# A change to a kernel

A Trainium2 kernel in Tile. Each change is traced through the code before it is run; then its result is given, and at the end why.

## The inputs

From the reference program:

~~~python
D_MODEL = 2048
BATCH = 1
SEQ = 256
DEPTH = 1
PLE_DIM = 256
MIX_WIDTH = D_MODEL
HG_KEY = 128
HG_VAL = 128
HG_WIDTH = MIX_WIDTH // 2
HG_HEADS = HG_WIDTH // HG_KEY
ATT_HEAD_DIM = 128
ATT_WIDTH = MIX_WIDTH - HG_WIDTH
ATT_HEADS = ATT_WIDTH // ATT_HEAD_DIM
DILATED_BRANCHES = ((128, 1), (512, 4), (2048, 16))
ATT_BLOCK = 128
CHUNK = 64
D_FF = 5632
CONV_WIDTH = 3
EPS = 1e-6
IN_SIZES = (HG_WIDTH, HG_WIDTH, HG_WIDTH, HG_WIDTH, ATT_WIDTH, ATT_WIDTH, ATT_WIDTH)
IN_COLS = sum(IN_SIZES)
Q_BLOCK = 128
MIX_WIDTH_2 = D_MODEL
DIFF_HEADS = 4
DIFF_QK_DIM = 128
DIFF_V_DIM = 2 * DIFF_QK_DIM
DIFF_WIDTH = DIFF_HEADS * DIFF_V_DIM
GMLP_CHUNK = 128
GMLP_GROUPS = 8
GMLP_GROUP_DIM = 128
GMLP_WIDTH = GMLP_GROUPS * GMLP_GROUP_DIM
IN_DIM = 3 * DIFF_HEADS * 2 * DIFF_QK_DIM // 2 * 2 // 2 * 1 + 0
IN_DIM = 2 * (DIFF_HEADS * 2 * DIFF_QK_DIM) + DIFF_WIDTH + 2 * GMLP_WIDTH
NUM_BUCKETS = 32
MAX_DISTANCE = 128
FFN_HIDDEN = ((8 * D_MODEL // 3 + 255) // 256) * 256
def setup_inputs(seed=0):
    out = dict(first_inputs(seed))
    for name, value in second_inputs(seed + 1).items():
        if name != "x":
            out[name + "_2"] = value
    return out
def setup_inputs(seed=0):
    import zlib
    import numpy as np
    out = dict(_drawn_inputs(seed))
    spreads = {}
    factors = {'conv_b': 2.922,
     'ffn_norm_g_2': 2.906,
     'lambda_q1_2': 5.532,
     'lambda_k2_2': 64.0,
     'subln_g_2': 3.622,
     'gmlp_ln_g_2': 5.632,
     'gmlp_ln_b_2': 23.254,
     'gmlp_b_2': 4.703}
    for name, (base, spread) in spreads.items():
        noise = np.random.default_rng([zlib.crc32(name.encode()), seed]).standard_normal(out[name].shape)
        drawn = base * np.exp(spread * noise) if base else spread * noise
        out[name] = __import__('jax').numpy.asarray(drawn.astype(out[name].dtype))
    for name, factor in factors.items():
        out[name] = (out[name] * factor).astype(out[name].dtype)
    return out
~~~

## The kernel

This version passes the check below. Parts that the changes do not touch are left out, as marked.

~~~python
import math
from contextlib import ExitStack
import numpy as np
import concourse.bass as bass
import concourse.tile as tile
from concourse import mybir
F32 = mybir.dt.float32
F32R = mybir.dt.float32r
AF = mybir.ActivationFunctionType
ALU = mybir.AluOpType
AX = mybir.AxisListType
PSUM = bass.MemoryType.PSUM
DRAM = bass.MemoryType.DRAM
P = 128
T = 256
D = 2048
KT = D // P
FF = 5632
FT = FF // P
EPS = 1e-6
NEG = -1e30
LOWF = 2.0 ** -60
LAM0 = 0.8 - 0.6 * math.exp(-0.3 * 0)
_CST = [("ln_mix_pre", 16), ("ln_mix_post", 16), ("ln_ffn_pre", 16), ("ln_ffn_post", 16),
        ("hgrn_norm", 8), ("attn_norm_g_2", 16), ("ffn_norm_g_2", 16), ("final_norm_g_2", 16),
        ("subln_g_2", 2), ("conv_b", 88), ("conv_w0", 88), ("conv_w1", 88), ("conv_w2", 88),
        ("lambda_q1_2", 1), ("lambda_k1_2", 1), ("lambda_q2_2", 1), ("lambda_k2_2", 1)]
_OFF = {}
_n = 0
for _name, _c in _CST:
    _OFF[_name] = _n
    _n += _c
NCST = _n
LEVELS_A = (64, 32, 16)
LEVELS_B = (8, 4, 2, 1)
class Unit:
    def __init__(self, src, pe, pre=None, post=None):
        self.src, self.pe, self.pre, self.post = src, pe, pre, post
class Kernel:
    LS = 3
    def __init__(self, ctx, tc, a, out, dbg=None, stop_after=None):
        self.ctx, self.tc, self.nc, self.a, self.out = ctx, tc, tc.nc, a, out
        self.dbg = dbg
        self.stop_after = stop_after
        self.units = []
        self.tasks = []
        self.flags = set()
        self.open = {}
        self.held = 0
        self.fsq = []
    def push(self, name, **kw):
        kw.setdefault("bufs", 1)
        cm = self.tc.tile_pool(name=name, reuse_waits="tile", **kw)
        pool = cm.__enter__()
        self.open[name] = (cm, pool)
        return pool
    def pop(self, name):
        cm, _ = self.open.pop(name)
        cm.__exit__(None, None, None)
    def spawn(self, gen, every=1, phase=0):
        self.tasks.append([gen, every, phase])
    def tick(self):
        for t in list(self.tasks):
            if t[0].gi_running or t not in self.tasks:
                continue
            if t[2] > 0:
                t[2] -= 1
                continue
            t[2] = t[1] - 1
            try:
                next(t[0])
            except StopIteration:
                self.tasks.remove(t)
    def flush(self):
        while any(not t[0].gi_running for t in self.tasks):
            self.tick()
    def rest(self, n):
        for _ in range(n):
            yield 0
    def until(self, flag):
        while flag not in self.flags:
            yield 0
    def setup(self):
        nc, a = self.nc, self.a
        self.cp = self.push("const")
        self.wp = self.push("weights")
        self.bp = self.push("acts")
        self.pm = self.push("psm", space=PSUM, bufs=2)
        self.psd = self.push("pss", space=PSUM, bufs=4)
        self.dp = self.push("dram", space=DRAM)
        self.buf = []
        for i in range(2):
            h = self.bp.tile([P, KT, T], F32R, name=f"bh{i}", tag=f"bh{i}")
            l = self.bp.tile([P, KT, T], F32R, name=f"bl{i}", tag=f"bl{i}")
            self.buf.append((h, l))
        self.cst = self.cp.tile([P, NCST], F32, name="cst", tag="cst")
        self.ident = self.cp.tile([P, P], F32, name="ident", tag="ident")
        self.ones = self.cp.tile([P, P], F32, name="ones", tag="ones")
        self.eps = self.cp.tile([P, 1], F32, name="eps", tag="eps")
        nc.gpsimd.memset(self.ones, 1.0)
        nc.gpsimd.memset(self.eps, EPS)
        nc.scalar.dma_start(out=self.cst[:, :KT], in_=a["cst"][:, :KT])
    def c(self, name, i):
        o = _OFF[name] + i
        return self.cst[:, o:o + 1]
    def small(self, shape, name, dt=F32, bufs=1, tag=None):
        return self.cp.tile(shape, dt, name=name, tag=tag or name, bufs=bufs)
    def side(self, name, n=512, count=1):
        while self.held + count > 4:
            yield 0
        self.held += count
        if count == 1:
            return self.psd.tile([P, 512], F32, name=name, tag="s")[:, :n]
        return [self.psd.tile([P, 512], F32, name=f"{name}{i}", tag="s")[:, :n] for i in range(count)]
    def done(self, count=1):
        self.held -= count
    def load(self, i):
        if i >= len(self.units):
            return
        u = self.units[i]
        u.raw = self.wp.tile([P, 1024], F32, name=f"raw{i}", tag="raw", bufs=3)
        self.nc.sync.dma_start(out=u.raw, in_=u.src)
    def split(self, i):
        if i >= len(self.units):
            return
        nc, u = self.nc, self.units[i]
        u.hi = self.wp.tile([P, 2, 512], F32R, name=f"whi{i}", tag="whi", bufs=4)
        u.lo = self.wp.tile([P, 2, 512], F32R, name=f"wlo{i}", tag="wlo", bufs=4)
        hf = u.hi.rearrange("p a b -> p (a b)")
        lf = u.lo.rearrange("p a b -> p (a b)")
        nc.scalar.copy(out=hf, in_=u.raw)
        nc.vector.tensor_tensor(out=lf, in0=u.raw, in1=hf.bitcast(F32), op=ALU.subtract)
    def run(self):
        n = len(self.units)
        LS = self.LS
        self.start()
        for i in range(LS + 2):
            self.first(i)
            self.load(i)
        for i in range(LS):
            self.first(i, True)
            self.split(i)
        for i in range(n):
            u = self.units[i]
            self.load(i + LS + 2)
            self.first(i + LS + 2)
            self.first(i + LS, True)
            self.split(i + LS)
            if u.pre:
                u.pre()
            u.pe(u.hi, u.lo)
            u.raw = u.hi = u.lo = None
            if u.post:
                u.post()
            self.tick()
        self.flush()
    def mm(self, out, lhsT, rhs, start, stop):
        self.nc.tensor.matmul(out, lhsT, rhs, start=start, stop=stop, skip_group_check=True)
    def group(self, name, w, g, form, acts, kus, epilogue, first=None, part=(True, True), hold=None, tail=None):
        st = hold if hold is not None else {}
        nk = len(kus)
        def mk(j, ku):
            def pe(hi, lo):
                if "ps" not in st:
                    st["ps"] = self.pm.tile([P, 1024], F32, name=f"ps_{name}_{g}", tag="m")
                ps = st["ps"]
                fst = part[0] and j == 0
                lst = part[1] and j == nk - 1
                if tail:
                    if j == 0:
                        self.held += 2
                        st["pc"] = [ps[:, 0:512]] + [self.psd.tile([P, 512], F32, name=f"tl{i}", tag="s")[:, :T]
                                                     for i in range(2)]
                    late = j >= nk - 2
                    kept = st.setdefault("kept", [])
                    kept.append((ku, hi, lo))
                    for i, (piece, ns) in enumerate(zip(st["pc"], ((0, 1), (2,), (3,)))):
                        if j == nk - 2 and i:
                            break
                        for ku_, hi_, lo_ in kept if i and late else kept[-1:]:
                            for q_, n in enumerate(ns):
                                for b in range(2):
                                    ah, al = acts(2 * ku_ + b)
                                    for q, (w_, m_) in enumerate(((hi_, ah), (hi_, al), (lo_, ah))):
                                        self.mm(piece[:, q_ * T:(q_ + 1) * T], w_[:, b, n * P:(n + 1) * P], m_,
                                                j == 0 and q_ + b + q == 0,
                                                ku_ == kus[-1] and b == 1 and q == 2)
                        if j == nk - 1:
                            tail(i, piece)
                    if j < nk - 2:
                        kept.clear()
                elif form == "B":
                    order = [(n, b) for n in range(4) for b in range(2)]
                    if first:
                        order = [(n, b) for b in range(2) for n in range(4)]
                    seen = set()
                    for n, b in order:
                        ah, al = acts(2 * ku + b)
                        for q, (w_, m_) in enumerate(((hi, ah), (hi, al), (lo, ah))):
                            bank = n // 2
                            s = fst and bank not in seen
                            seen.add(bank)
                            self.mm(ps[:, n * T:(n + 1) * T], w_[:, b, n * P:(n + 1) * P], m_,
                                    s, lst and b == 1 and q == 2)
                else:
                    order = [(t, b) for t in range(2) for b in range(2)]
                    if first:
                        order = [(t, b) for b in range(2) for t in range(2)]
                    seen = set()
                    for t, b in order:
                        ah, al = acts(2 * ku + b)
                        for q, (w_, m_) in enumerate(((hi, ah), (hi, al), (lo, ah))):
                            s = fst and t not in seen
                            seen.add(t)
                            self.mm(ps[:, t * 512:(t + 1) * 512], m_[:, t * P:(t + 1) * P], w_[:, b, :],
                                    s, lst and b == 1 and q == 2)
            def post():
                ps = st.pop("ps")
                r = epilogue(ps)
                if r is not None and next(r, self) is not self:
                    self.spawn(r, phase=1)
            self.units.append(Unit(self.a[w][g, ku], pe, None,
                                   post if part[1] and j == nk - 1 else None))
        for j, ku in enumerate(kus):
            mk(j, ku)
    def rstd(self, ss, n, name, out=None):
        nc = self.nc
        if out is None:
            out = self.small([P, n], name)
        nc.scalar.activation(out=out, in_=ss, func=AF.Ln, scale=1.0 / D, bias=self.eps)
        nc.scalar.activation(out=out, in_=out, func=AF.Exp, scale=-0.5)
        return out
    def scaled(self, ps, dst, rbc, nb=2):
        for b in range(nb):
            yield self.nc.vector.tensor_tensor(
                out=dst[:, 2 * b:2 * b + 2, :],
                in0=ps[:, b * 512:(b + 1) * 512].rearrange("p (a t) -> p a t", a=2),
                in1=rbc.unsqueeze(1).to_broadcast([P, 2, T]), op=ALU.mult)
    def pair(self, hi, lo, src, scale=None):
        self.part_hi(hi, src, scale)
        self.part_lo(lo, hi, src, scale)
    def part_hi(self, hi, src, scale=None):
        if scale is None:
            self.nc.scalar.copy(out=hi, in_=src)
        else:
            self.nc.scalar.activation(out=hi, in_=src, func=AF.Copy, scale=scale)
    def part_lo(self, lo, hi, src, scale=None):
        if scale is None:
            self.nc.vector.tensor_tensor(out=lo, in0=src, in1=hi.bitcast(F32), op=ALU.subtract)
        else:
            self.nc.vector.scalar_tensor_tensor(out=lo, in0=src, scalar=scale, in1=hi.bitcast(F32),
                                                op0=ALU.mult, op1=ALU.subtract)
    def pair_stages(self, out, gain):
        def parts(c):
            if gain:
                return [(slice(k, k + 1), self.c(gain, k)) for k in (2 * c, 2 * c + 1)]
            return [(slice(2 * c, 2 * c + 2), None)]
        def hi(c):
            for k, g in parts(c):
                self.part_hi(out[0][:, k, :], self.h[:, k, :], g)
        def lo(c):
            for k, g in parts(c):
                self.part_lo(out[1][:, k, :], out[0][:, k, :], self.h[:, k, :], g)
        return hi, lo
    def start(self):
        nc, a = self.nc, self.a
        p1 = self.p1 = self.push("p1")
        self.xc = {}
        self.acc = self.p1.tile([P, 2, T], F32, name="acc", tag="sm", bufs=2)
        nc.gpsimd.memset(self.acc, 0.0)
        warm = self.psd.tile([P, 512], F32, name="warm", tag="s")
# ... lines 272 to 274 left out
        self.kL = p1.tile([P, 1152], F32R, name="kL", tag="kL")
        self.kM = p1.tile([P, 8, P], F32, name="kM", tag="kM")
        self.kAB = p1.tile([P, 384], F32, name="kAB", tag="kAB")
# ... lines 278 to 281 left out
        self.spawn(self.lower_bound(), phase=1)
    def constants(self):
        nc, a = self.nc, self.a
        kl32 = self.p1.tile([P, 1152], F32, name="kl32", tag="v")
        nc.gpsimd.dma_start(out=self.cst[:, KT:], in_=a["cst"][:, KT:])
        nc.gpsimd.dma_start(out=self.ident, in_=a["kI"])
        yield 0
        nc.gpsimd.dma_start(out=kl32, in_=a["kL"])
        yield 0
        nc.gpsimd.dma_start(out=self.kM, in_=a["kM"])
        nc.gpsimd.dma_start(out=self.kAB, in_=a["kAB"])
        yield from self.rest(4)
        for c in (0, 384, 768):
            self.nc.scalar.copy(out=self.kL[:, c:c + 384], in_=kl32[:, c:c + 384])
            yield 0
    def first(self, c, go=False):
        if c >= 8:
            return
        nc, p1 = self.nc, self.p1
        if not go:
            xc = p1.tile([P, 2, T], F32, name=f"x{c}", tag="e", bufs=4)
            self.xc[c] = xc
            nc.sync.dma_start(out=xc, in_=self.a["xT"][:, 2 * c:2 * c + 2, :])
            return
        bh, bl = self.buf[0]
        xc = self.xc.pop(c)
        for j in range(2):
            k = 2 * c + j
            self.pair(bh[:, k, :], bl[:, k, :], xc[:, j, :], self.c("ln_mix_pre", k))
        sq = p1.tile([P, 2, T], F32, name=f"xsq{c}", tag="zq", bufs=4)
        nc.gpsimd.tensor_tensor(out=sq, in0=xc, in1=xc, op=ALU.mult)
        nc.gpsimd.tensor_tensor(out=self.acc, in0=self.acc, in1=sq, op=ALU.add)
    def sumsq_bc(self, parts, name):
        ss = yield from self.side(name, T)
        for i, p_ in enumerate(parts):
            self.mm(ss, self.ones, p_, i == 0, i == len(parts) - 1)
        return ss
    def sumsq_col(self, parts, name):
        ss = yield from self.side(name, 2)
        for t in range(2):
            for i, p_ in enumerate(parts):
                self.mm(ss[:, t:t + 1], p_[:, t * P:(t + 1) * P], self.ones[:, 0:1],
                        t == 0 and i == 0, i == len(parts) - 1)
        return ss
    def stats1(self):
        parts = [self.acc[:, j, :] for j in range(2)]
        ss = yield from self.sumsq_bc(parts, "ss1")
        sc = yield from self.sumsq_col(parts, "ss1c")
        self.acc = None
        yield 0
        self.rstd(ss, T, "rbc", self.rbc)
        self.rstd(sc, 2, "rcol", self.rcol)
        self.done(2)
        self.flags.add("r1")
    def lower_bound(self):
        nc, a = self.nc, self.a
        p1 = self.p1
        lg = p1.tile([8, P], F32, name="lg", tag="s2", bufs=3)
        e = p1.tile([8, P], F32, name="lge", tag="s2", bufs=3)
        nc.gpsimd.dma_start(out=lg, in_=a["lbl"])
        yield from self.rest(4)
        nc.gpsimd.tensor_tensor(out=e, in0=lg, in1=lg, op=ALU.subtract)
        yield 0
        nc.scalar.activation(out=e, in_=e, func=AF.Exp)
        yield 0
        r = lg
        nc.vector.reciprocal(out=r, in_=e)
        yield 0
        nc.gpsimd.tensor_tensor(out=e, in0=e, in1=r, op=ALU.mult)
        nc.gpsimd.tensor_tensor(out=e, in0=e, in1=e, op=ALU.subtract)
        scr = self.dp.tile([8, P], F32, name="lbscr", tag="lbscr")
        nc.gpsimd.dma_start(out=scr, in_=e)
        yield 0
        self.lb = p1.tile([P, 2, 1024], F32, name="lb", tag="att")
        src = bass.AP(scr.tensor, scr.offset, [[0, P], [1, 1024]])
        nc.gpsimd.dma_start(out=self.lb[:, 0, :], in_=src)
        nc.gpsimd.tensor_scalar(out=self.lb[:, 1, :], in0=self.lb[:, 0, :], scalar1=-1.0, scalar2=1.0,
                                op0=ALU.mult, op1=ALU.add)
        self.flags.add("lb")
    def phase1(self):
        self.t1 = {}
        acts = lambda k: (self.buf[0][0][:, k, :], self.buf[0][1][:, k, :])
        kus = range(8)
        G = lambda nm, g, form, ep, **k: self.group("w_in", "w_in", g, form, acts, kus, ep, **k)
        def tl(nm, tag=None):
            if nm not in self.t1:
                self.t1[nm] = self.p1.tile([P, 2048], F32, name=nm, tag=tag or nm)
            return self.t1[nm]
        def ep_f(i):
            def ep(ps):
                nc = self.nc
                yield from self.until("r1")
                yield from self.until("lb")
                f = tl("f").rearrange("p (t k) -> p t k", t=2)
                c0 = i * 512
                for t in range(2):
                    s = self.p1.tile([P, 512], F32, name=f"sg{i}{t}", tag="sm", bufs=2)
                    nc.scalar.activation(out=s, in_=ps[:, t * 512:(t + 1) * 512], func=AF.Sigmoid,
                                         scale=self.rcol[:, t:t + 1])
                    nc.gpsimd.tensor_tensor(out=s, in0=s, in1=self.lb[:, 1, c0:c0 + 512], op=ALU.mult)
                    nc.gpsimd.tensor_tensor(out=f[:, t, c0:c0 + 512], in0=s, in1=self.lb[:, 0, c0:c0 + 512],
                                            op=ALU.add)
                    yield 0
                if i == 1:
                    self.spawn(self.logs())
            return ep
        def ep_silu(nm, i):
            def ep(ps):
                nc = self.nc
                if nm == "q":
                    q = tl(nm).rearrange("p (h t) -> p h t", h=8)[:, 4 * i:4 * i + 4, :]
                    yield from self.until("logs")
                else:
                    q = self.p1.tile([P, 4, T], F32, name=f"g{i}", tag="att")
                for b, _ in enumerate(self.scaled(ps, q, self.rbc)):
                    nc.scalar.activation(out=q[:, 2 * b:2 * b + 2, :], in_=q[:, 2 * b:2 * b + 2, :], func=AF.Silu)
                    if nm == "g":
                        for j in range(2):
                            h = 4 * i + 2 * b + j
                            self.pair(self.buf[1][0][:, h, :], self.buf[1][1][:, h, :], q[:, 2 * b + j, :],
                                      self.c("hgrn_norm", h))
                    yield 0
                self.flags.add(f"{nm}{i}")
                if nm == "g" and i == 1:
                    self.nc.scalar.preload_act_table_set("natural_log_exp_and_others")
                    for h in range(8):
                        self.spawn(self.hgrn_head(h), phase=1 + 7 * h)
            return ep
        def ep_tok(nm, i):
            def ep(ps):
                nc = self.nc
                if nm == "v":
                    v = tl("v").rearrange("p (t k) -> p t k", t=2)[:, :, i * 512:(i + 1) * 512]
                else:
                    v = self.t1["av"] = self.t1["att"][:, 2].rearrange("p (t k) -> p t k", t=2)
                for t in range(2):
                    nc.scalar.activation(out=v[:, t, :], in_=ps[:, t * 512:(t + 1) * 512], func=AF.Copy,
                                         scale=self.rcol[:, t:t + 1])
                self.flags.add(f"{nm}{i}")
            return ep
        def ep_att(nm, i):
            def ep(ps):
                if nm == "aq":
                    if i:
                        yield from self.until("att0")
                    self.t1["att"] = self.p1.tile([P, 3, 1024], F32, name=f"att{i}", tag="att")
                z = self.t1[nm] = self.t1["att"][:, 0 if nm == "aq" else 1].rearrange("p (h t) -> p h t", h=4)
                for _ in self.scaled(ps, z, self.rbc):
                    pass
                self.flags.add(f"{nm}{i}")
                if nm == "ak":
                    for j in range(4):
                        self.spawn(self.att_head(i, j), phase=1 + 2 * j)
                yield 0
            return ep
        G("f", 2, "A", ep_f(0), first=True)
        G("f", 3, "A", ep_f(1))
        G("q", 0, "B", ep_silu("q", 0))
        G("q", 1, "B", ep_silu("q", 1))
        G("g", 6, "B", ep_silu("g", 0))
        G("g", 7, "B", ep_silu("g", 1))
        G("v", 4, "A", ep_tok("v", 0))
        G("v", 5, "A", ep_tok("v", 1))
        for i in range(2):
            G("aq", 8 + i, "B", ep_att("aq", i))
            G("ak", 10 + i, "B", ep_att("ak", i))
            G("av", 12 + i, "A", ep_tok("av", i))
    def logs(self):
        nc, p1 = self.nc, self.p1
        f = self.t1["f"].rearrange("p (t k) -> p t k", t=2)
        kT = self.t1["k"] = p1.tile([P, 2048], F32, name="k", tag="k")
        for j in range(4):
            pt = yield from self.side(f"ft{j}")
            for i in range(4):
                h, t = 2 * j + i // 2, i % 2
                nc.tensor.transpose(pt[:, i * P:(i + 1) * P], f[:, t, h * P:(h + 1) * P], self.ident)
            nc.scalar.activation(out=kT[:, j * 512:(j + 1) * 512], in_=pt, func=AF.Identity, scale=-1.0,
                                 bias=self.ones[:, 0:1])
            self.done()
            if j % 2:
                for t in range(2):
                    fs = f[:, t, (j // 2) * 512:(j // 2 + 1) * 512]
                    w = p1.tile([P, 512], F32, name=f"lw{j}{t}", tag="sm", bufs=2)
                    nc.vector.tensor_scalar(out=w, in0=fs, scalar1=LOWF, scalar2=1.0 / LOWF, op0=ALU.min,
                                            op1=ALU.mult)
                    nc.vector.tensor_scalar(out=fs, in0=fs, scalar1=LOWF, scalar2=None, op0=ALU.max)
                    nc.scalar.activation(out=w, in_=w, func=AF.Ln)
                    nc.scalar.activation(out=fs, in_=fs, func=AF.Ln)
                    nc.gpsimd.tensor_tensor(out=fs, in0=fs, in1=w, op=ALU.add)
                    yield 0
            else:
                yield 0
        self.flags.add("logs")
    def hgrn_head(self, h):
        nc, p1 = self.nc, self.p1
        hs = slice(h * P, (h + 1) * P)
        lf = self.t1["f"].rearrange("p (t k) -> p t k", t=2)[:, :, hs]
        qT = self.t1["q"].rearrange("p (h t) -> p h t", h=8)[:, h, :]
        kT = self.t1["k"].rearrange("p (h t) -> p h t", h=8)[:, h, :]
        lh = p1.tile([P, 2, P], F32R, name=f"lh{h}", tag="lh", bufs=2)
        ll = p1.tile([P, 2, P], F32R, name=f"ll{h}", tag="ll", bufs=2)
        self.part_hi(lh, lf)
        yield 0
        self.part_lo(ll, lh, lf)
        yield 0
        es, zqs, s_ = [None] * 2, [None] * 2, [None] * 2
        zk128 = p1.tile([P, P], F32, name=f"zx{h}", tag="zx", bufs=2)
        ts = [slice(t * P, (t + 1) * P) for t in range(2)]
        def decay(t):
            es[t] = []
            for b in range(2):
                c0 = 640 if b else (128 if t else 0)
                pd = yield from self.side(f"d{h}{t}{b}")
                self.mm(pd, lh[:, t, :], self.kL[:, c0:c0 + 512], True, False)
                self.mm(pd, ll[:, t, :], self.kL[:, c0:c0 + 512], False, True)
                e = p1.tile([P, 4, P], F32, name=f"e{h}{t}{b}", tag="e", bufs=4)
                nc.scalar.activation(out=e.rearrange("p a t -> p (a t)"), in_=pd, func=AF.Exp)
                self.done()
                es[t].append(e)
        def sides(t):
            q4 = qT[:, ts[t]].unsqueeze(1).to_broadcast([P, 4, P])
            k4 = kT[:, ts[t]].unsqueeze(1).to_broadcast([P, 4, P])
            zqs[t] = []
            for b in range(2):
                e = es[t][b]
                zq = p1.tile([P, 4, P], F32, name=f"zq{h}{t}{b}", tag="zq", bufs=4)
                nc.vector.tensor_tensor(out=zq, in0=e, in1=q4, op=ALU.mult)
                nc.gpsimd.tensor_tensor(out=e, in0=e, in1=k4, op=ALU.mult)
                zqs[t].append(zq)
            if t == 0:
                nc.gpsimd.tensor_copy(out=zk128, in_=es[0][0][:, 0, :])
        def scores(t):
            out = yield from self.side(f"sc{h}{t}", count=2)
            for b in range(2):
                zk, zq = es[t][b], zqs[t][b]
                sc = out[b]
                if b == 0:
                    o = 0 if t else 1
                    for i in range(3):
                        self.mm(sc[:, i * P:(i + 1) * P], zk[:, o + i, :], zq[:, o + i, :], i == 0, True)
                    self.mm(sc[:, 384:512], kT[:, ts[t]], qT[:, ts[t]], False, True)
                else:
                    for i in range(4):
                        self.mm(sc[:, i * P:(i + 1) * P], zk[:, i, :], zq[:, i, :], i == 0, True)
            return out
        def mask(t, sc):
            s_[t] = p1.tile([P, P], F32, name=f"s{h}{t}", tag="st", bufs=4)
            s2 = p1.tile([P, P], F32, name=f"s2{h}{t}", tag="s2", bufs=3)
            for b in range(2):
                m = p1.tile([P, 4, P], F32, name=f"m{h}{t}{b}", tag="sm", bufs=2)
                nc.vector.tensor_tensor(out=m, in0=sc[b].rearrange("p (a t) -> p a t", a=4),
                                        in1=self.kM[:, 4 * b:4 * b + 4, :], op=ALU.mult)
                nc.vector.tensor_reduce(out=(s_[t], s2)[b], in_=m.rearrange("p a t -> p t a"), op=ALU.add, axis=AX.X)
                self.done()
                if b == 0:
                    yield 0
            nc.gpsimd.tensor_tensor(out=s_[t], in0=s_[t], in1=s2, op=ALU.add)
        yield from decay(0)
        yield 0
        sides(0)
        yield 0
        yield from decay(1)
        yield 0
        sc = yield from scores(0)
        sides(1)
        yield 0
        yield from mask(0, sc)
        sc = yield from scores(1)
        sx = yield from self.side(f"sx{h}", P)
        self.mm(sx, zk128, zqs[1][0][:, 3, :], True, True)
        sxs = p1.tile([P, P], F32, name=f"sxs{h}", tag="s2", bufs=3)
        nc.scalar.copy(out=sxs, in_=sx)
        self.done()
        yield 0
        yield from mask(1, sc)
        yield 0
        mh, ml = self.buf[1][0][:, h, :], self.buf[1][1][:, h, :]
        o = p1.tile([P, T], F32, name=f"oo{h}", tag="oo", bufs=2)
        nc.gpsimd.tensor_tensor(out=o, in0=mh.bitcast(F32), in1=ml.bitcast(F32), op=ALU.add)
        yield from self.until(f"v{h // 4}")
        v = self.t1["v"].rearrange("p (t k) -> p t k", t=2)
        ot = yield from self.side(f"o{h}", T)
        self.mm(ot[:, 0:P], v[:, 0, hs], s_[0], True, True)
        self.mm(ot[:, P:T], v[:, 0, hs], sxs, False, False)
        self.mm(ot[:, P:T], v[:, 1, hs], s_[1], False, True)
        yield 0
        sq = p1.tile([P, T], F32, name=f"osq{h}", tag="osq", bufs=2)
        nc.scalar.activation(out=sq, in_=ot, func=AF.Square)
        nc.vector.tensor_tensor(out=o, in0=ot, in1=o, op=ALU.mult)
        self.done()
        yield 0
        ss = yield from self.sumsq_bc([sq], f"oss{h}")
        yield 0
        nc.scalar.activation(out=sq, in_=ss, func=AF.Ln, scale=1.0 / P, bias=self.eps)
        self.done()
        nc.scalar.activation(out=sq, in_=sq, func=AF.Exp, scale=-0.5)
        nc.gpsimd.tensor_tensor(out=o, in0=o, in1=sq, op=ALU.mult)
        yield 0
        self.part_hi(mh, o)
        yield 0
        self.part_lo(ml, mh, o)
        self.flags.add(f"mix{h}")
    def att_head(self, i, j):
        nc, p1 = self.nc, self.p1
        aq, ak = self.t1["aq"], self.t1["ak"]
        hs = slice(j * P, (j + 1) * P)
        ps = yield from self.side(f"as{i}{j}", 384)
        self.mm(ps[:, 0:P], aq[:, j, 0:P], ak[:, j, 0:P], True, True)
        self.mm(ps[:, P:384], aq[:, j, P:T], ak[:, j, :], False, True)
        yield 0
        cs = (slice(0, P), slice(P, 384))
        lg = p1.tile([P, 384], F32, name=f"alg{i}{j}", tag="alg", bufs=2)
        mx = p1.tile([P, 4], F32, name=f"amx{i}{j}", tag="amx", bufs=2)
        nc.vector.scalar_tensor_tensor(out=lg, in0=ps, scalar=P ** -0.5, in1=self.kAB, op0=ALU.mult, op1=ALU.add)
        self.done()
        for t in range(2):
            nc.vector.tensor_reduce(out=mx[:, t:t + 1], in_=lg[:, cs[t]], op=ALU.max, axis=AX.X)
        nc.vector.tensor_scalar(out=mx[:, 0:2], in0=mx[:, 0:2], scalar1=-1.0, scalar2=None, op0=ALU.mult)
        yield 0
        for t in range(2):
            nc.scalar.activation(out=lg[:, cs[t]], in_=lg[:, cs[t]], func=AF.Exp, bias=mx[:, t:t + 1],
                                 accum_out=mx[:, 2 + t:3 + t])
        yield 0
        nc.vector.reciprocal(out=mx[:, 2:4], in_=mx[:, 2:4])
        for t in range(2):
            nc.gpsimd.tensor_scalar(out=lg[:, cs[t]], in0=lg[:, cs[t]], scalar1=mx[:, 2 + t:3 + t], scalar2=None,
                                    op0=ALU.mult)
        yield 0
        yield 0
        pt = yield from self.side(f"apt{i}{j}", 384)
        for b in range(3):
            nc.tensor.transpose(pt[:, b * P:(b + 1) * P], lg[:, b * P:(b + 1) * P], self.ident)
        yield 0
        pT = p1.tile([P, 384], F32, name=f"apT{i}{j}", tag="apT", bufs=4)
        nc.scalar.copy(out=pT, in_=pt)
        self.done()
        yield 0
        yield from self.until(f"av{i}")
        av = self.t1["av"]
        ot = yield from self.side(f"ao{i}{j}", T)
        self.mm(ot[:, 0:P], av[:, 0, hs], pT[:, 0:P], True, True)
        self.mm(ot[:, P:T], av[:, 0, hs], pT[:, P:2 * P], False, False)
        self.mm(ot[:, P:T], av[:, 1, hs], pT[:, 2 * P:384], False, True)
        if j == 3:
            self.flags.add(f"att{i}")
        yield 0
        k = 8 + 4 * i + j
        self.part_hi(self.buf[1][0][:, k, :], ot)
        yield 0
        self.part_lo(self.buf[1][1][:, k, :], self.buf[1][0][:, k, :], ot)
        self.done()
        self.flags.add(f"mix{k}")
    def enter2(self):
        self.flush()
        self.pop("p1")
        nc = self.nc
        hp = self.hp = self.push("res")
        self.h = hp.tile([P, KT, T], F32, name="h", tag="h")
        nc.gpsimd.dma_start(out=self.h, in_=self.a["xT"])
        self.ple("p2T")
    def ple(self, name):
        raw = self.hp.tile([P, 2, T], F32, name=f"{name}r", tag="sq", bufs=2)
        self.nc.gpsimd.dma_start(out=raw, in_=self.a[name])
        self.ph, self.pl = (t[:, KT - 2:, :] for t in self.buf[0])
        self.pair(self.ph, self.pl, raw)
    def new_acc(self, name):
        self.acc = self.hp.tile([P, 2, T], F32, name=name, tag="acc")
        self.nc.gpsimd.memset(self.acc, 0.0)
    def add_sq(self, src, psum=False):
        sq = self.hp.tile([P, 2, T], F32, name="sq", tag="sq", bufs=2)
        self.nc.scalar.activation(out=sq, in_=src, func=AF.Square)
        self.nc.gpsimd.tensor_tensor(out=self.acc, in0=self.acc, in1=sq, op=ALU.add)
    def wait(self, flag):
        while flag not in self.flags:
            self.tick()
    def stats(self, flag, col=False):
        parts = [self.acc[:, j, :] for j in range(2)]
        ss = yield from self.sumsq_bc(parts, "ss")
        sc = (yield from self.sumsq_col(parts, "ssc")) if col else None
        yield 0
        self.rstd(ss, T, "rbc", self.rbc)
        if col:
            self.rstd(sc, 2, "rcol", self.rcol)
        self.done(2 if col else 1)
        self.flags.add(flag)
    def post_norm(self, name, out, gain, nxt):
        sqs = []
        def ep(g):
            def f(ps):
                nc = self.nc
                if g == 0:
                    self.yp = self.push(f"y{name}", side="right")
                    self.y = self.yp.tile([P, KT, T], F32, name=f"y{name}", tag="y")
                    self.new_acc(f"acc{name}")
                for b in range(2):
                    sq = self.hp.tile([P, 2, T], F32, name=f"ysq{g}{b}", tag="sq", bufs=2)
                    nc.scalar.activation(out=sq.rearrange("p a t -> p (a t)"), in_=ps[:, b * 512:(b + 1) * 512],
                                         func=AF.Square)
                    if g < 3:
                        nc.gpsimd.tensor_tensor(out=self.acc, in0=self.acc, in1=sq, op=ALU.add)
                    else:
                        sqs.append(sq)
                    for j in range(2):
                        k = 4 * g + 2 * b + j
                        nc.vector.tensor_scalar(out=self.y[:, k, :], in0=ps[:, (2 * b + j) * T:(2 * b + j + 1) * T],
                                                scalar1=self.c(name, k), scalar2=None, op0=ALU.mult)
                    if g < 3:
                        yield 0
                if g == 3:
                    self.spawn(self.post_finish(name, sqs, out, gain, nxt), phase=1)
            return f
        return ep
    def post_finish(self, name, sqs, out, gain, nxt):
        nc = self.nc
        ss = yield from self.sumsq_bc([self.acc[:, j, :] for j in range(2)]
                                      + [q[:, j, :] for q in sqs for j in range(2)], f"ss{name}")
        sqs.clear()
        rb = self.yp.tile([P, T], F32, name=f"rb{name}", tag="rb")
        nc.scalar.preload_act_table_set("natural_log_exp_and_others")
        self.rstd(ss, T, "rb", rb)
        self.done()
        if gain:
            self.new_acc(f"acn{name}")
        r2 = rb.unsqueeze(1).to_broadcast([P, 2, T])
        yield 0
        def mult(c):
            cs = slice(2 * c, 2 * c + 2)
            nc.gpsimd.tensor_tensor(out=self.y[:, cs, :], in0=self.y[:, cs, :], in1=r2, op=ALU.mult)
        def add(c):
            cs = slice(2 * c, 2 * c + 2)
            nc.vector.tensor_tensor(out=self.h[:, cs, :], in0=self.h[:, cs, :], in1=self.y[:, cs, :], op=ALU.add)
# ... lines 713 to 728 left out
    def phase2(self):
        b1 = self.buf[1]
        def acts(k):
            assert f"mix{k}" in self.flags, k
            return b1[0][:, k, :], b1[1][:, k, :]
        ep = self.post_norm("ln_mix_post", self.buf[0], "ln_ffn_pre", lambda: self.stats("r3"))
        A, B = [0, 1, 2, 4, 5], [3, 6, 7]
        def ep0(ps):
            self.enter2()
            return ep(0)(ps)
# ... lines 739 to 745 left out
        self.plu = self.dp.tile([4, P, 1024], F32, name="plu", tag="plu")
        def ep_pl(g):
            def f(ps):
                t = self.yp.tile([P, 2, 512], F32, name=f"plu{g}", tag="plu", bufs=2)
                for b in range(2):
                    self.nc.scalar.copy(out=t[:, b, :], in_=ps[:, b * 512:(b + 1) * 512])
                yield 0
                self.nc.sync.dma_start(out=self.plu[g], in_=t.rearrange("p a t -> p (a t)"))
            return f
# ... lines 755 to 757 left out
    def hid(self, k):
        if k < KT:
            return tuple(t[:, k, :] for t in self.hid0)
        return tuple(t[:, k - KT, :] for t in self.hid1)
    def hid_pair(self, j, src):
        t = self.hid0 if 2 * j < KT else self.hid1
        k = 2 * j if 2 * j < KT else 2 * j - KT
        self.pair(t[0][:, k:k + 2, :], t[1][:, k:k + 2, :], src)
    def new_hid(self, name, b):
        self.hid0 = self.buf[b]
        hq = self.push(name)
        self.hid1 = tuple(hq.tile([P, FT - KT, T], F32R, name=f"{name}{x}", tag=x) for x in "hl")
    def phase3(self):
        b0 = self.buf[0]
        acts = lambda k: (b0[0][:, k, :], b0[1][:, k, :])
        def ep(j):
            def f(ps):
                nc = self.nc
                if j == 0:
# ... lines 777 to 780 left out
                    for i in range(2):
                        z = self.zp.tile([P, 4, T + 2], F32, name=f"z{i}", tag=f"z{i}")
# ... lines 783 to 788 left out
                cv = self.zp.tile([P, 4, T], F32, name=f"cv{j}", tag="cv", bufs=2)
# ... lines 790 to 805 left out
    def phase4(self):
        ep = self.post_norm("ln_ffn_post", self.buf[0], None, None)
        def ep0(ps):
            self.flush()
            self.pop("conv")
            self.ple("pT")
            return ep(0)(ps)
        for g in range(4):
            self.group("w_down", "w_down", g, "B", self.hid, range(FT // 2), ep(g) if g else ep0)
        def ep_pe(g):
            def f(ps):
                if g == 0:
                    self.pop("hid")
                    self.early6()
                    pp = self.gp = self.push("pe")
                    self.pe = pp.tile([P, KT, T], F32, name="pe", tag="pe")
                pe = self.pe[:, 4 * g:4 * g + 4, :].rearrange("p a t -> p (a t)")
                for b in range(2):
                    self.nc.scalar.copy(out=pe[:, b * 512:(b + 1) * 512], in_=ps[:, b * 512:(b + 1) * 512])
            return f
# ... lines 826 to 828 left out
    def gate_ep(self, g, ps, pe, stages):
        nc = self.nc
        c = slice(4 * g, 4 * g + 4)
        s = self.gp.tile([P, 4, T], F32, name=f"gs{g}", tag="gs", bufs=2)
# ... lines 833 to 843 left out
    def sq_stage(self, c):
        self.add_sq(self.h[:, 2 * c:2 * c + 2, :])
# ... lines 846 to 848 left out
        def ep(g):
            def f(ps):
                if g == 0:
                    self.new_acc("acc5")
                yield from self.gate_ep(g, ps, self.pe, (*self.pair_stages(self.buf[1], "attn_norm_g_2"),
                                                         self.sq_stage))
                if g == 3:
                    yield from self.rest(2)
                    yield from self.stats("r6", True)
            return f
        for g in range(4):
            self.group("w_pg", "w_pg", g, "B", acts, range(8), ep(g), first=g == 0)
    def phase6(self):
# ... lines 862 to 864 left out
        G = lambda g, form, ep, **k: self.group("w_in_2", "w_in_2", g, form, acts, range(8), ep, **k)
        def ep_u(i):
            def ep(ps):
                nc = self.nc
                if i == 0:
                    yield from self.until("r6")
                    self.enter6()
                u = t6("u")[:, 4 * i:4 * i + 4, :]
                for b, _ in enumerate(self.scaled(ps, u, self.rbc)):
                    nc.scalar.activation(out=u[:, 2 * b:2 * b + 2, :], in_=u[:, 2 * b:2 * b + 2, :],
                                         func=AF.Gelu_apprx_tanh)
                    yield 0
            return ep
        def ep_g(i):
            def ep(ps):
                nc = self.nc
                for t in range(2):
                    c = slice(i * 512, (i + 1) * 512)
                    nc.scalar.activation(out=t6("v")[:, t, c], in_=ps[:, t * 512:(t + 1) * 512],
                                         func=AF.Gelu_apprx_tanh, scale=self.rcol[:, t:t + 1])
                    nc.vector.bn_stats(out=t6("st")[:, t, i, :], in_=t6("v")[:, t, c])
                yield 0
                if i == 1:
                    yield from self.gmlp()
            return ep
        def ep_qk(nm, i):
            def ep(ps):
                if i and nm == "zq":
                    self.wait("diff1")
                z = self.t6[nm] = self.p6.tile([P, 4, T], F32, name=f"{nm}{i}", tag=nm)
                for _ in self.scaled(ps, z, self.rbc):
                    pass
                if nm == "zk":
                    for h in (2 * i, 2 * i + 1):
                        self.spawn(self.diff_head(h), phase=2 + 3 * (h % 2))
            return ep
        def ep_v(i):
            def ep(ps):
                nc = self.nc
                v = self.t6["zv"] = self.p6.tile([P, 2, 512], F32, name=f"zv{i}", tag="zv")
                for t in range(2):
                    nc.scalar.activation(out=v[:, t, :], in_=ps[:, t * 512:(t + 1) * 512], func=AF.Copy,
                                         scale=self.rcol[:, t:t + 1])
                self.flags.add(f"zv{i}")
            return ep
# ... lines 910 to 917 left out
    def enter6(self):
        nc, t6 = self.nc, self.t6
        self.flush()
        self.pop("pe")
        p6 = self.p6 = self.push("p6")
        t6["u"] = p6.tile([P, 8, T], F32, name="gu", tag="gu")
        t6["v"] = p6.tile([P, 2, 1024], F32, name="gv", tag="gv")
        t6["st"] = p6.tile([P, 2, 2, 6], F32, name="gst", tag="gst")
    def early6(self):
# ... lines 927 to 929 left out
        t6["ln"] = pa.tile([P, 2, 1024], F32, name="gln", tag="gln")
        t6["bs"] = pa.tile([P, 8, P], F32, name="gbs", tag="gbs")
        t6["ws"] = pa.tile([P, 8, P], F32, name="gws", tag="gws")
        t6["t5"] = pa.tile([P, 4, 384], F32, name="t5", tag="t5")
# ... lines 934 to 938 left out
        t6["lam"] = pa.tile([P, 4], F32, name="lam", tag="lam")
        t6["sg"] = pa.tile([P, 2], F32, name="sg", tag="sg")
        self.spawn(self.t5_bias(), phase=10)
    def t5_bias(self):
# ... lines 943 to 951 left out
        oh = gp.tile([P, 384], F32, name="t5oh", tag="t5oh")
        rb = gp.tile([P, 4, P], F32, name="t5rb", tag="t5rb")
# ... lines 954 to 960 left out
        scr = self.dp.tile([P, 4, 384], F32, name="t5scr", tag="t5scr")
        tb = gp.tile([P, 4, 384], F32, name="t5t", tag="t5t")
# ... lines 963 to 977 left out
    def gmlp(self):
# ... lines 979 to 981 left out
        mv = p6.tile([P, 2, 4], F32, name="gmv", tag="gmv")
# ... lines 983 to 1000 left out
    def gmlp_group(self, g):
# ... lines 1002 to 1006 left out
        s = p6.tile([P, T], F32, name=f"gs{g}", tag="gsp", bufs=3)
# ... lines 1008 to 1018 left out
    def diff_head(self, h):
# ... lines 1020 to 1022 left out
        pss = yield from self.side(f"dp{h}", 384, 2)
# ... lines 1024 to 1032 left out
        lg = p6.tile([P, 2, 384], F32, name=f"dl{h}", tag="dl", bufs=2)
        mx = p6.tile([P, 2, 2, 2], F32, name=f"dm{h}", tag="dm", bufs=2)
# ... lines 1035 to 1062 left out
        aT = p6.tile([P, 384], F32, name=f"da{h}", tag="aT", bufs=3)
# ... lines 1064 to 1076 left out
        sq = p6.tile([P, 2, T], F32, name=f"dq{h}", tag="oT", bufs=3)
# ... lines 1078 to 1083 left out
        r = p6.tile([P, T], F32, name=f"dr{h}", tag="dr", bufs=2)
# ... lines 1085 to 1087 left out
        o2 = p6.tile([P, 2, T], F32, name=f"do2{h}", tag="oT", bufs=3)
# ... lines 1089 to 1115 left out
    def phase7(self):
        b0 = self.buf[0]
        def acts(k):
            assert f"mixb{k}" in self.flags, k
            return b0[0][:, k, :], b0[1][:, k, :]
        A, B = [4, 5, 6, 7, 0, 1], [2, 3]
        def ep(g):
            return self.residual_ep(g, self.buf[1], "ffn_norm_g_2", "r8")
        def ep0(ps):
            self.flush()
            self.pop("p6")
            self.pop("p6a")
            self.new_acc("acc7")
            return ep(0)(ps)
# ... lines 1130 to 1137 left out
    def phase8(self):
        b1 = self.buf[1]
        acts = lambda k: (b1[0][:, k, :], b1[1][:, k, :])
        def ep(j):
            def f(ps):
# ... lines 1143 to 1147 left out
                z = self.zp.tile([P, 4, T], F32, name=f"gl{j}", tag="z", bufs=2)
# ... lines 1149 to 1157 left out
    def phase9(self):
        def ep0(ps):
            self.flush()
            self.pop("glu")
            return self.residual_ep(0, self.buf[1], None, None)(ps)
        for g in range(4):
            self.group("w2", "ffn_w2_2", g, "B", self.hid, range(FT // 2),
                       self.residual_ep(g, self.buf[1], None, None) if g else ep0)
    def phase10(self):
        b1 = self.buf[1]
        acts = lambda k: (b1[0][:, k, :], b1[1][:, k, :])
        def ep(g):
            def f(ps):
                nc = self.nc
                if g == 0:
# ... lines 1173 to 1175 left out
                    self.hg = self.gp.tile([P, KT, T], F32, name="hg", tag="hg")
                    self.plt = self.gp.tile([P, KT, T], F32, name="plt", tag="plt")
# ... lines 1178 to 1181 left out
                def nxt(c):
                    for j in (2 * c, 2 * c + 1):
                        nc.scalar.activation(out=self.hg[:, j, :], in_=self.h[:, j, :], func=AF.Copy,
                                             scale=self.c("final_norm_g_2", j))
                    self.sq_stage(c)
# ... lines 1187 to 1195 left out
    def last_piece(self, i, ps):
        nc = self.nc
        k, n = ((12, 2), (14, 1), (15, 1))[i]
        s = self.gp.tile([P, n, T], F32, name=f"gsl{i}", tag=f"gsl{i}")
# ... lines 1200 to 1205 left out
        sq = self.gp.tile([P, n, T], F32, name=f"fsq{i}", tag=f"fsq{i}")
# ... lines 1207 to 1214 left out
        def scale(eng, c, n):
            eng.tensor_tensor(out=self.hg[:, c:c + n, :], in0=self.hg[:, c:c + n, :],
                              in1=self.rbc.unsqueeze(1).to_broadcast([P, n, T]), op=ALU.mult)
        def store(c, n):
            nc.sync.dma_start(out=self.out[:, c:c + n, :], in_=self.hg[:, c:c + n, :])
# ... lines 1220 to 1229 left out
def _level_mats():
    t = np.arange(P)
    r = t[:, None]
    def lev(m):
        bit = (t // m) % 2 == 1
        c = np.where(bit, (t // m) * m, (t // m + 1) * m)
        return np.where(bit, (r >= c) & (r <= t), (r > t) & (r < c)).astype(np.float32)
    k128 = (r > t).astype(np.float32)
    q128 = (r <= t).astype(np.float32)
    L = [k128] + [lev(m) for m in LEVELS_A] + [q128] + [lev(m) for m in LEVELS_B]
    s = t[:, None]
    def own(m):
        return ((s // (2 * m) == t // (2 * m)) & ((s // m) % 2 == 0) & ((t // m) % 2 == 1)).astype(np.float32)
    M = [own(m) for m in LEVELS_A] + [(s == t).astype(np.float32)] + [own(m) for m in LEVELS_B]
    return np.concatenate(L, 1), np.stack(M, 1)
def _dilated_bias():
    t = np.arange(T)[:, None]
    s = np.arange(T)[None, :]
    d = t - s
    c = (d <= 128) * 1 + (d % 4 == 0) * 1 + (d % 16 == 0) * 1
    c = np.where(d >= 0, c, 0)
    b = np.where(c > 0, np.log(np.maximum(c, 1)), NEG).astype(np.float32)
    return np.concatenate([b[:P, :P], b[P:, :]], 1)
def _bucket_onehot():
    rel = np.arange(384) - 255
    n = np.abs(rel)
    large = 7 + sum((n >= e).astype(np.int64) for e in (8, 12, 16, 23, 32, 46, 64, 91))
    b = np.where(rel > 0, 16, 0) + np.where(n < 8, n, large)
    return (np.arange(P)[:, None] == b[None, :]).astype(np.float32)
def _units(w, blocks=None):
    if blocks is not None:
        w = np.concatenate([w[:, b:e] for b, e in blocks], 1)
    K, N = w.shape
    return np.ascontiguousarray(
        w.reshape(K // 256, 2, P, N // 512, 512).transpose(3, 0, 2, 1, 4).reshape(N // 512, K // 256, P, 1024))
def _featT(x):
    return np.ascontiguousarray(x.T.reshape(-1, P, x.shape[0]).transpose(1, 0, 2))
def _col(v):
    return v.reshape(-1, P).T
def layout(i):
    i = {k: np.asarray(v) for k, v in i.items()}
    L, M = _level_mats()
# ... lines 1272 to 1303 left out
def build(tc, a, out, dbg=None, stop_after=None):
    with ExitStack() as ctx:
        k = Kernel(ctx, tc, a, out, dbg, stop_after)
        with tc.manual_schedule():
            k.setup()
            for n in range(1, (stop_after or 10) + 1):
                getattr(k, f"phase{n}")()
            k.run()
            if dbg:
                dbg(k)
            while k.open:
                k.pop(list(k.open)[-1])
def kernel(**inputs):
# ... lines 1317 to 1320 left out
    a = {n: nc.dram_tensor(n, v.shape, mybir.dt.from_np(v.dtype), kind="ExternalInput").ap()
         for n, v in arrays.items()}
    out = nc.dram_tensor("out", (P, KT, T), F32, kind="ExternalOutput").ap()
# ... lines 1324 to 1329 left out
~~~

## The check

Each version is built for the chip and then run in the instruction-level simulator with its race detector on. The run must end, and the outputs must be finite and agree with the reference within bounds. A version can fail by a data race, a semaphore race, a deadlock, NaN or inf, wrong values, a read of memory that it has not written, or a refusal by the build. The simulator fills memory that was never written with NaN and refuses most reads of bytes that still belong to an earlier tile. Tile gives a tile its slot at its first write; tiles of one tag take their slots in the order in which the code first writes them, while other ready work may be reordered; a deadlock over slots is found when the kernel is built.

## Change 1, to the kernel above

~~~diff
--- before.py
+++ after.py
@@ -47,6 +47,7 @@
         self.flags = set()
         self.open = {}
         self.held = 0
+        self.freed = 0
         self.fsq = []
     def push(self, name, **kw):
         kw.setdefault("bufs", 1)
@@ -60,6 +61,7 @@
     def spawn(self, gen, every=1, phase=0):
         self.tasks.append([gen, every, phase])
     def tick(self):
+        self.held, self.freed = self.held - self.freed, 0
         for t in list(self.tasks):
             if t[0].gi_running or t not in self.tasks:
                 continue
@@ -113,7 +115,7 @@
             return self.psd.tile([P, 512], F32, name=name, tag="s")[:, :n]
         return [self.psd.tile([P, 512], F32, name=f"{name}{i}", tag="s")[:, :n] for i in range(count)]
     def done(self, count=1):
-        self.held -= count
+        self.freed += count
     def load(self, i):
         if i >= len(self.units):
             return
@@ -417,6 +419,7 @@
                 for t in range(2):
                     nc.scalar.activation(out=v[:, t, :], in_=ps[:, t * 512:(t + 1) * 512], func=AF.Copy,
                                          scale=self.rcol[:, t:t + 1])
+                yield 0
                 self.flags.add(f"{nm}{i}")
             return ep
         def ep_att(nm, i):
~~~

### Trace

1. The diff, hunk by hunk.
- Hunk 1 adds the counter `self.freed = 0`.
- Hunk 2: `tick` begins with `held -= freed; freed = 0`.
- Hunk 3: `done` adds to `freed`, so `held` falls only at the next `tick`. This touches the bookkeeping of tag "s" in pool `pss` (4 PSUM slots).
- Hunk 4: `yield 0` in `ep_tok`'s `ep`, before `flags.add`. The function becomes a generator; it touches `f"v{i}"`, `f"av{i}"`, `t1["av"]`, `t1["v"]`.

2. Can tag "s" be over-subscribed? `side` waits `while self.held + count > 4`. The delayed `held` is never below the old value at the same point, so no fifth live tile is granted. Closed.

3. Can `side` spin for ever at build? A task holding slots while asking for more: in `hgrn_head`, `mask(0, sc)` calls `done()` for b=1, then `scores(1)` asks for 2 in the same tick. It yields holding nothing, and the next tick clears `freed`. After `scores(1)` it holds 2 and asks for `sx` (1). Two heads each holding 2 and both asking for `sx` would lock at held=4. Heads are spawned with `phase=1 + 7 * h`; a head runs about 9 ticks from start to `scores(1)` without stalls, then drops its pair two ticks later. A lock needs head h+1 to take its pair while head h still waits for `sx`: head h then holds 2, h+1 holds 2. Head h runs first in `tasks`, so it gets `sx` as soon as held ≤ 3; h+1 needs held ≤ 2, which implies h was served first. No lock from this pair. `flush` and `wait` call `tick`, so `freed` drains there too.

4. Hunk 4 in `post`: `next(r, self)` runs both activations at once, as before, then spawns the rest with `phase=1`. The tick after this unit skips it; the next tick adds the flag. The flag is 2 ticks later. The writes of `v`/`av` precede the flag in both versions, so readers behind `until` see written data.

5. Timeline. Each group has 8 units, one tick per unit: g1 ends at unit 47, v0 55, v1 63, aq0 71, ak0 79, av0 87, aq1 95, ak1 103, av1 111. Phase 2 starts at unit 112.

6. att0: heads spawn at unit 79, phases 1,3,5,7, about 7 ticks to `until("av0")`; flag at tick 88. Head 3 sets "att0" after its `ot` matmuls; `aq1` waits on `until("att0")` before taking the single "att" slot. Heads read `self.t1["av"]` after the `until`, and `t1["aq"]`, `t1["ak"]` at start (ticks 80–86), before `aq1` rebinds at 95 or later. If `aq1` were delayed past unit 103, `ak1` would write into the old tile; att0 is set at tick 93 without stalls, so this does not arise on the counted schedule.

7. The build-time asserts. Phase 2's `acts` has `assert f"mix{k}" in self.flags`. A = [0,1,2,4,5] needs mix 0–5 and 8–11; B = [3,6,7] needs mix 6,7,12–15. The order of the A and B groups lies in left-out lines 739–745. Head 7 of hgrn starts at tick 47+1+49 = 97 and runs about 20 ticks, ending near 117 plus stalls. att1 heads start at 104–110, reach `until("av1")` by 111–117; flag now at 112 rather than 111; mix follows 2 ticks after `ot`, so mix15 near 119–121 plus stalls. With `pm` bufs=2, at most two groups can hold part A open: 10 units, 112–121, then B needs mix6,7 at 122, mix12,13 at 123, mix14,15 at 124. Each `side` after a `done` now costs up to one extra tick when held is near 4. In `hgrn_head`, `decay` takes 1, frees 1, takes 1: pending counts stack, so with att heads holding `ot` for 2 ticks and `ps`, `pt` for 1, stalls rise in ticks 104–120. Head 7 could gain several ticks; margin is roughly 5.

8. SBUF tag order. Shifted interleaving changes how many heads overlap on "lh"/"ll" (2), "e", "zq" (4), "zx", "oo" (2), "alg" (2). A head uses all 4 "e" tiles; head h+1's `decay(0)` (7+2 ticks after h starts) reuses h's `e[0]`, whose readers `scores(0)` come at h's tick 5, and `decay(1)` at h+1's tick 4 (h's tick 11) reuses `e[1]`, read by `scores(1)` at h's tick 8. Margin is 3–4 ticks. If head h stalls more than that while h+1 does not, the ACT write of the new `e` precedes in program order the PE read that releases the slot; with PE blocked on `pd` slots this can form a slot cycle. Stalls hit both heads, and h has priority in task order, so relative drift stays small. "alg" bufs=2 with heads 2 ticks apart and lifetime about 5 ticks: head j+2 writes `lg` at its tick 1, head j's tick 5, the same tick as j's transposes, and after them in task order. A stall of head j at `side("apt")` by one tick puts j+2's DVE write of `lg` before j's transposes. PE order then: j+2's `ps` matmul earlier, j's transposes need a `pt` slot; that slot may be j+2's `ps` bank, released only by the blocked DVE write. With FIFO reuse of "s" slots and the new stalls making held=4 common in ticks 80–90, this cycle is plausible. However, the deferred `done` keeps a slot freed this tick from being reused in it, which only partly guards this.

9. Phases 6–10 depend on left-out lines of `diff_head`, `gmlp`, `phase7`; not decided here.

10. Weighing. No certain fault in data or sync: writes precede flags, `held` stays conservative. Possible faults, in order met: a slot cycle on "alg"/"s" around ticks 84–90 (deadlock), then a missed `mix` assert near units 122–124 (refusal). The riskiest new access is `t1["av"]` behind the delayed flag, closed by `yield from self.until(f"av{i}")`. The forecast is a narrow pass.

Verdict before the run: it passes the check (chance of passing: 50 in 100).

### Result

The version deadlocked.

~~~text
DeadlockException: Deadlock detected!
Tile alg02_2951 (needed by I-2953, InstTensorScalarPtr from kernel.py::598) is waiting for a slot of tag 'alg' of pool 'p1' (bufs=2); all of that tag's slots are held by alg00_2799, alg01_2875.
Tile raw92_2999 (needed by I-3000, InstDMACopy from kernel.py::124) is waiting for a slot of tag 'raw' of pool 'weights' (bufs=3); all of that tag's slots are held by raw89_2881, raw90_2922, raw91_2957.
Tile sx4_2990 (needed by I-2991, InstMatmult from kernel.py::160) is waiting for a slot of tag 's' of pool 'pss' (bufs=4); all of that tag's slots are held by as02_2919, sc401_2902, sc410_2980, sc411_2981.
If the tiles on a line above must be live at the same time, raise bufs= for their tag or give some of them another tag.
  line 1327, in kernel: with tile.TileContext(nc) as tc:
~~~

## Trying a fix

Step 8 found it: `alg02` waits behind `alg00` and `alg01`, while `as02` keeps the "s" slot that `sx4` needs ahead of head 0's transposes. Hunk 3 set it off. Letting "alg" and "apT" share their six slots covers late transposes without more SBUF.

~~~diff
--- before.py
+++ after.py
@@ -594,5 +594,5 @@
         yield 0
         cs = (slice(0, P), slice(P, 384))
-        lg = p1.tile([P, 384], F32, name=f"alg{i}{j}", tag="alg", bufs=2)
+        lg = p1.tile([P, 384], F32, name=f"alg{i}{j}", tag="alg", bufs=6)
         mx = p1.tile([P, 4], F32, name=f"amx{i}{j}", tag="amx", bufs=2)
         nc.vector.scalar_tensor_tensor(out=lg, in0=ps, scalar=P ** -0.5, in1=self.kAB, op0=ALU.mult, op1=ALU.add)
@@ -616,5 +616,5 @@
             nc.tensor.transpose(pt[:, b * P:(b + 1) * P], lg[:, b * P:(b + 1) * P], self.ident)
         yield 0
-        pT = p1.tile([P, 384], F32, name=f"apT{i}{j}", tag="apT", bufs=4)
+        pT = p1.tile([P, 384], F32, name=f"apT{i}{j}", tag="alg", bufs=6)
         nc.scalar.copy(out=pT, in_=pt)
         self.done()
~~~

Four heads overlap at most, and each needs either `lg` or `pT` once its transposes are traced, so six shared slots suffice. The total stays 2 + 4 tiles of one shape. The order of the code is unchanged, and the failing build already got past the `mix` asserts. The remaining risk is a hidden cycle, such as "amx" with two slots when head starts bunch, or one in the hgrn tags. A pass is more likely. Chance of passing: 75 in 100.

The patched version passed the check.

The run bears out both the slot cycle on "alg" and the shared pool; nothing was run on a chip. The patch cures the fault: more heads can hold `lg` while transposes come late. The order of the traced code stays the same, though sharing a tag makes the first writes of `lg` and `pT` take their slots in code order. It keeps all four hunks. "amx", also written per head with `bufs=2`, passed unchanged, so the run shows no need to mend it.

## Why change 1 failed

By the rule that the check states, a tile takes its slot at its first write, and an older tile gives its slot up only after its last use. Here that last use is the transposes of `lg`. Before the change, `self.held -= count` let heads 3 and 4 of `hgrn_head` lower the count from 4 to 2 at tick 85, so attention head 0 got `pt` before head 2 wrote its `lg`. With the change, head 2's write of `lg` is traced at tick 85 without head 0's transposes before it. At tick 86 `sx4` is traced, still ahead of those transposes. The matmul of `sx4` needs an "s" slot, but `as02` is read by the blocked VectorE write of `lg` itself, and the mask multiplications that read the scores of `hgrn_head` 4 and are traced later wait behind that write in VectorE's queue. The write waits for `alg00`, whose transposes wait behind `sx4` in TensorE's queue, so the cycle closes.

On a chip. The build stops while the instructions are being ordered, so no program exists and nothing reaches a chip.

The trace in hindsight. Step 8 named the hazard ("A stall of head j at `side("apt")` by one tick") but never counted `held` at tick 85. It left the cycle "plausible" and said that the deferred `done` "partly guards this", though the deferral is what causes the stall. Counting yields in `hgrn_head` and `att_head` gives `held` = 4 there. The blocked TensorE instruction is `sx4`'s matmul, not a transpose waiting on the `as02` bank.

Corrections:
- Step 3: `scores(1)` comes 7 ticks after the start, not 9. Step 8 has it at 8.
- Step 7: head 0 starts at tick 51, so head 7 starts at 100, not 97, and runs 16 ticks unstalled, not 20.
- Step 7: a `side` can lose more than one tick. Head 0 asks for `pt` at tick 85, finds `held` at 4 again at 86 because head 4 of `hgrn_head` takes three slots first, and gets it at 87.
- Step 10: the `mix` asserts run during tracing, before scheduling, so they held. The patched version traces the same order, so they hold there too. The forecast of a pass was wrong.

To carry over. When a change delays the release count that gates hand-interleaved generator tasks, count that value tick by tick wherever one task's last read of a tile and another task's first write into the same tag's slot lie so close, in one tick for example, that a delay can swap them. If the reader stalls there, follow each engine's queue for a cycle over slots.
